# A change to a kernel

A Trainium2 kernel in raw Bass. Each change is traced through the code before it is run; then its result is given, and at the end why.

## The inputs

From the reference program:

~~~python
D_MODEL = 1024
BATCH = 1
SEQ = 2048
DEPTH = 1
DEC_BATCH = 1
DEC_SEQ = 64
PAST_LEN = 128
CHUNK = 64
ATTN_HEADS = 4
ATTN_HEAD_DIM = D_MODEL // 16
D_ATTN_QK = ATTN_HEADS * 2 * ATTN_HEAD_DIM
D_ATTN = ATTN_HEADS * 2 * ATTN_HEAD_DIM
REC_HEADS = 4
REC_KEY_DIM = D_MODEL // 8
REC_VAL_DIM = D_MODEL // 8
D_REC_K = REC_HEADS * REC_KEY_DIM
D_REC = REC_HEADS * REC_VAL_DIM
D_MIX = D_ATTN + D_REC
SPLIT_SIZES = (D_ATTN_QK, D_ATTN_QK, D_ATTN, D_ATTN, D_REC_K, D_REC_K, D_REC, D_REC)
PROJ_WIDTH = 2 * D_ATTN_QK + 2 * D_ATTN + 2 * D_REC_K + 2 * D_REC
Q_BLOCK = 128
EPS = 1e-6
ATTN_SCALE = ATTN_HEAD_DIM ** -0.5
kernel_name = 'hybrid_diffattn_hgrn2_streaming'
_drawn_inputs = setup_inputs
def setup_inputs(seed: int = 0) -> dict:
    key = jax.random.key(seed)
    ks = jax.random.split(key, 13)
    nrm = jax.random.normal
    f32 = jnp.float32
    return {
        'x_prompt': nrm(ks[0], (BATCH, SEQ, D_MODEL), f32),
        'x_sample': nrm(ks[1], (DEC_BATCH, DEC_SEQ, D_MODEL), f32),
        'cache_k': nrm(ks[2], (DEPTH, DEC_BATCH, PAST_LEN, ATTN_HEADS, 2 * ATTN_HEAD_DIM), f32),
        'cache_v': nrm(ks[3], (DEPTH, DEC_BATCH, PAST_LEN, ATTN_HEADS, 2 * ATTN_HEAD_DIM), f32),
        'state_h': 0.5 * nrm(ks[4], (DEPTH, DEC_BATCH, REC_HEADS, REC_KEY_DIM, REC_VAL_DIM), f32),
        'norm_g': 1.0 + 0.02 * nrm(ks[5], (DEPTH, D_MODEL), f32),
        'w_in': nrm(ks[6], (DEPTH, D_MODEL, PROJ_WIDTH), f32) * D_MODEL ** -0.5,
        'lambda_qk': 0.1 * nrm(ks[7], (DEPTH, 4, ATTN_HEAD_DIM), f32),
        'subln_g': 1.0 + 0.02 * nrm(ks[8], (DEPTH, 2 * ATTN_HEAD_DIM), f32),
        'rec_lb': 0.1 * nrm(ks[9], (DEPTH + 1, D_REC_K), f32),
        'rec_norm_g': 1.0 + 0.02 * nrm(ks[10], (DEPTH, REC_VAL_DIM), f32),
        'w_out': nrm(ks[11], (DEPTH, D_MIX, D_MODEL), f32) * D_MIX ** -0.5,
        'final_g': 1.0 + 0.02 * nrm(ks[12], (D_MODEL,), f32),
    }
def setup_inputs(seed=0):
    import zlib
    import numpy as np
    out = dict(_drawn_inputs(seed))
    spreads = {}
    factors = {}
    for name, (base, spread) in spreads.items():
        noise = np.random.default_rng([zlib.crc32(name.encode()), seed]).standard_normal(out[name].shape)
        drawn = base * np.exp(spread * noise) if base else spread * noise
        out[name] = jnp.asarray(drawn.astype(out[name].dtype))
    for name, factor in factors.items():
        out[name] = (out[name] * factor).astype(out[name].dtype)
    return out
~~~

## The kernel

This version passes the check below. Parts that the changes do not touch are left out, as marked.

~~~python
from contextlib import ExitStack
import numpy as np
import concourse.bass as bass
from concourse import mybir
P = 128
D_MODEL = 1024
SEQ = 2048
DEC = 64
PAST = 128
HEADS = 4
HD = 64
VD = 128
CHUNK = 64
KT = D_MODEL // P
PT = SEQ // P
NT = PT + 1
SAMPLE = NT - 1
SLOTS = NT + 1
CACHE_SLOT = PT
# ... lines 20 to 22 left out
NX = NS + 2
EPS = 1e-6
SCALE = HD ** -0.5
# ... lines 26 to 30 left out
def keys_of(t):
    if t < PT:
        return 0, P * (t + 1)
    return CACHE_SLOT * P, PAST + DEC
# ... lines 35 to 37 left out
def blocks_of(t, c):
    k0, w, _ = chunks_of(t)[c]
    return [(b, (k0 + b) // P, min(P, w - b)) for b in range(0, w, P)]
# ... lines 41 to 53 stand in the diff
def build(nc, x_prompt, x_sample, cache_k, cache_v, state_h, norm_g, w_in, lambda_qk, subln_g, rec_lb,
          rec_norm_g, w_out, final_g, y_prompt, y_sample, new_k_prompt, new_v_prompt, new_h_prompt,
          new_k_sample, new_v_sample, new_h_sample):
    f32, f32r, i32 = mybir.dt.float32, mybir.dt.float32r, mybir.dt.int32
    ALU, ACT, AX = mybir.AluOpType, mybir.ActivationFunctionType, mybir.AxisListType
    ctx = ExitStack()
    with ctx:
# ... lines 61 to 68 left out
        xs = nc.dram_tensor("xs", [NT, P, 2 * KT * P], f32).ap()
        mix = nc.dram_tensor("mix", [NT, P, 2, HEADS, VD], f32).ap()
        w_hi = sb("w_hi", [P, KT, 1024], f32r)
        w_lo = sb("w_lo", [P, KT, 1024], f32r)
        w_raw = sb("w_raw", [P, RAWRING, 1024])
        xr = sb("xr", [P, XRING, 2, KT, P], f32r)
        kp = sb("kp", [P, 2, SLOTS * P], f32r)
        vv = sb("vv", [P, SLOTS, VD])
        scores = sb("scores", [P, 2, SEQ])
        bias = sb("bias", [P, SEQ])
# ... lines 79 to 92 left out
        dd = sb("dd", [P, NX, P])
        xx = sb("xx", [P, NX, P])
# ... lines 95 to 100 left out
        state = sb("state", [P, P])
        state_s = sb("state_s", [P, P])
        mx = sb("mx", [P, 2, 2, P])
# ... lines 104 to 117 stand in the diff
        lb = sb("lb", [P, HEADS])
        oml = sb("oml", [P, HEADS])
        lbh = sb("lbh", [P, 2])
# ... lines 121 to 125 left out
        tsq = sb("tsq", [P, 2])
        tms = sb("tms", [P, 2])
        trs = sb("trs", [P, 2])
# ... lines 129 to 138 left out
        PER = dict(
            w_hi_ready=KT, w_freed=KT - 1, proj_b=NT, proj_done=NT, a_evac=NT, b_evac=NT, qk_split=NT,
# ... lines 141 to 150 left out
        PRIMED_BY = dict(gpsimd=("gates", "k_out0", "k_out1", "v_out", "mix_out0", "mix_out1", "h_out",
                                 "y_out0", "y_out1"),
                         vector=("qk_split", "pb_free", "fin_done", "qk_free", "fo_add"),
# ... lines 154 to 160 stand in the diff
            "apart", "fo_t", "fo_hi", "fo_lo", "fo_mm", "fo_add", "fo_sq", "fo_rs", "fo_y"]}
        def need(eng, h, name, n):
            eng.wait_ge(S[name], h * PER[name] + (PRIME.get(name, 0) + n))
        def apart(eng):
            eng.sem_inc(S["apart"], 1)
# ... lines 166 to 172 left out
        for t in range(NT + 1):
            if t > 0:
# ... lines 175 to 178 left out
                for part in range(2):
                    qk_use["rec", t - 1, part] = len(qk_use)
# ... lines 181 to 189 left out
        assert len(t_use) == T_USES and len(qk_use) == QK_USES and T_USES % 2 == 0 and QK_USES % 2 == 0
        XR_PER = [len(range(s, NT, XRING)) for s in range(XRING)]
        x_rows = x_prompt[0].rearrange("(t p) d -> t p d", p=P)
        y_rows = y_prompt[0].rearrange("(t p) d -> t p d", p=P)
        def flat(ap):
            return ap.rearrange("o p d -> (o p) d")
# ... lines 196 to 217 stand in the diff
                             ).then_inc(S[f"xs_out{t % XRING}"], 16)
            def x_load(t):
                slot = t % XRING
                sp.dma_start(xr[:, slot].rearrange("p a k c -> p (a k c)").bitcast(f32), xs[t]
# ... lines 222 to 230 stand in the diff
                             ).then_inc(S["const_in"], 16)
                sp.dma_start(gains2[:, 0, :], subln_g[0:1, :].to_broadcast([P, VD])).then_inc(S["const_in"], 16)
                sp.dma_start(gains2[:, 1, :], rec_norm_g[0:1, :].to_broadcast([P, VD])).then_inc(S["const_in"], 16)
# ... lines 234 to 243 stand in the diff
                sp.dma_start(mix[t, :, :, bass.ds(h, 1), :].rearrange("p b o c -> p b (o c)"),
                             mx[:, t % 2, :, :]).then_inc(S[f"mix_out{t % 2}"], 16)
                if t == PT - 1:
                    sp.dma_start(new_h_prompt[0, 0, bass.ds(h, 1)].rearrange("o d v -> (o d) v"), state[:, :]
                                 ).then_inc(S["h_out"], 16)
            def head(h, last):
                def one_head(ap):
                    return ap[:, bass.ds(h, 1), :].rearrange("t o d -> t (o d)")
                first = isinstance(h, int) and h == 0
                following = None if last else h + 1
                def raw_ahead(kt):
                    name, n = lo_of(RAWRING + kt)
# ... lines 256 to 268 stand in the diff
                        apart(sp)
                        x_load(t + 2)
                    if t == 1:
                        if first:
                            need(sp, h, "proj_done", 1)
                        sp.dma_start(kc[:, :], one_head(cache_k[0, 0])).then_inc(S["cache_in"], 16)
# ... lines 275 to 310 stand in the diff
                need(sp, h, "h_out", 32)
                apart(sp)
                need(sp, h, "v_out", 16 * NT)
                apart(sp)
# ... lines 315 to 319 left out
            apart(sp)
            need(sp, HEADS - 1, "mix_out1", 16 * ODD)
            apart(sp)
            sp.dma_start(gains[:, :], final_g.rearrange("(o d) -> o d", o=1).to_broadcast([P, D_MODEL])
                         ).then_inc(S["gains_in"], 16)
            def load_heads(i, par):
                if not (isinstance(i, int) and i == 0):
                    sp.wait_ge(S["fo_t"], 2 * i + (par - 1))
                    apart(sp)
                sp.dma_start(scores[:, 0, 1024 * par:1024 * par + 1024],
                             mix[bass.ds(2 * i + par, 1)].rearrange("o p b h c -> (o p) (b h c)")
                             ).then_inc(S[f"mixin{par}"], 16)
            def load_rows(i, par):
                sp.dma_start(scores[:, 1, 1024 * par:1024 * par + 1024], flat(x_rows[bass.ds(2 * i + par, 1)])
                             ).then_inc(S[f"rowsin{par}"], 16)
            def epi_store(i, par):
                sp.wait_ge(S["fo_y"], 2 * i + (par + 1))
                apart(sp)
# ... lines 338 to 355 left out
            sp.dma_start(scores[0:DEC, 1, 0:1024], x_sample[0]).then_inc(S["rowsin0"], 16)
            epi_store(PAIRS - 1, 1)
            sp.wait_ge(S["fo_y"], NT)
            sp.dma_start(y_sample[0], xn[0:DEC, 0, :]).then_inc(S["y_out0"], 16)
            past(sp, "y_out0", 16 * EVEN)
            apart(sp)
            past(sp, "y_out1", 16 * ODD)
            apart(sp)
            need(sp, HEADS - 1, "k_out0", 16 * EVEN)
            apart(sp)
            need(sp, HEADS - 1, "k_out1", 16 * ODD)
            apart(sp)
        @block.tensor
        def _(pe):
# ... lines 370 to 372 left out
            def x_transposes(t):
                pe.wait_ge(S["x_rows"], t + 1)
                if t >= 2:
                    need(pe, 0, "t_evac", t_use["k", t - 2] + 1)
                if t > 0:
                    pe.wait_ge(S["x_lo"], t)
                for kt in range(KT):
                    last = tr(tb[:, kt // 4, P * (kt % 4):P * (kt % 4) + P], x_norm[:, P * kt:P * kt + P],
# ... lines 381 to 387 stand in the diff
                if first:
                    pe.wait_ge(S["x_hi"], t + 1)
                    pe.wait_ge(S["x_lo"], t + 1)
                else:
                    pe.wait_ge(S[f"xr_in{slot}"], (h - 1) * (16 * XR_PER[slot]) + 16 * (t // XRING + 1))
                for b in (1, 0):
# ... lines 394 to 396 left out
                    for kt in range(KT):
                        if t == 0 and b == 1:
                            name, n = lo_of(kt)
                            need(pe, h, "w_hi_ready", kt + 1)
                            need(pe, h, name, n)
                        for part in range(2):
                            x = xr[:, slot, part, kt, :]
                            for w in ((w_hi, w_lo) if part == 0 else (w_hi,)):
                                last = mm(pab[:, b, :], x, w[:, kt, 512 * b:512 * b + 512],
                                          start=(kt == 0 and part == 0 and w is w_hi),
                                          stop=(kt == KT - 1 and part == 1))
# ... lines 408 to 414 stand in the diff
                    last.then_inc(S[("proj_done", "proj_b")[b]], 1)
                    if b == 1:
                        for c, m in units[KT - 1:]:
                            qk(h, t - 1, c, m)
            def rec_scores(h, t):
                n = P if t < PT else DEC
                need(pe, h, "k_decayed", t + 1)
                need(pe, h, "q_decayed", t + 1)
                for part, blocks in enumerate((range(1, 5), range(5, NS))):
                    u = qk_use["rec", t, part]
                    need(pe, h, "qk_free", u - 1)
                    for j, b in enumerate(blocks):
                        q = NS - 2 if b == 1 else b - 2
                        last = mm(qkb[:, u % 2, P * j:P * j + P], kl[:, b, :], ql[:, q, :], start=True, stop=True)
                last.then_inc(S["kscore_done"], 1)
                need(pe, h, "fin_done", t)
                apart(pe)
                tr(oar[0:n, 1, 256:384], kl[:, 0, 0:n], ident[:, :]).then_inc(S["kd_t"], 1)
            def rec_output(h, t):
                n = P if t < PT else DEC
# ... lines 435 to 438 left out
                if t == SAMPLE:
# ... lines 440 to 445 left out
            def attend(h, t, first):
                need(pe, h, "combined", t + 1)
                if t == SAMPLE:
# ... lines 449 to 451 left out
                if first and t + 2 < NT:
                    pe.wait_ge(S["x_lo"], t + 3)
                def transposes(c):
                    u = t_use["at", t, c]
                    need(pe, h, "t_evac", u - 1)
                    apart(pe)
                    for b, _, n in blocks_of(t, c):
                        last = tr(tb[0:n, u % 2, b:b + P], scores[:, 0, chunks[c][2] + b:chunks[c][2] + b + n],
                                  ident[:, :])
                    last.then_inc(S["at_t"], 1)
                def values(c):
# ... lines 463 to 465 left out
                    for j, (b, slot, n) in enumerate(blocks):
                        last = mm(oar[:, 0, 0:VD], at[0:n, u % 2, b:b + P], vv[0:n, slot, :],
                                  start=(c == 0 and j == 0), stop=(c == len(chunks) - 1 and j == len(blocks) - 1))
                    return last
                transposes(0)
                for c in range(len(chunks)):
                    if c + 1 < len(chunks):
                        transposes(c + 1)
# ... lines 474 to 480 stand in the diff
                need(pe, h, "nat_b", t + 1)
                tr(tb[:, u % 2, 0:P], nb[:, 0, :], ident[:, :])
                tr(tb[:, u % 2, P:2 * P], rc[:, 1, :], ident[:, :])
                tr(tb[:, u % 2, 2 * P:3 * P], nb[:, 1, :], ident[:, :]).then_inc(S["rect_t"], 1)
            def transpose_qk(h, t):
# ... lines 486 to 488 left out
                for j in range(4):
                    last = tr(tb[:, u % 2, P * j:P * j + P], qn[:, j, :].bitcast(f32), ident[:, :])
                last.then_inc(S["q_t"], 1)
                u = t_use["k", t]
                need(pe, h, "t_evac", u - 1)
                if t == SAMPLE:
                    need(pe, h, "cache_split", 1)
                    for j in range(4):
                        last = tr(tb[:, u % 2, P * j:P * j + P], qn[:, (6, 4, 7, 5)[j], :].bitcast(f32), ident[:, :])
                else:
                    for j in range(2):
                        last = tr(tb[:, u % 2, P * j:P * j + P], qn[:, 4 + j, :].bitcast(f32), ident[:, :])
                last.then_inc(S["k_t"], 1)
            def qk_units(t):
                return [(c, m) for c in range(len(chunks_of(t))) for m in range(2)]
            def qk(h, t, c, m):
# ... lines 505 to 509 left out
                for part in range(2):
                    last = mm(qkb[:, u % 2, 0:w], q2[:, m, part, :], kp[:, m, k0:k0 + w],
                              start=(part == 0), stop=(part == 1))
                last.then_inc(S["qk_done"], 1)
            def head(h, first):
# ... lines 515 to 532 left out
            def epi_transposes(i, par):
# ... lines 534 to 538 left out
                for kt in range(KT):
                    last = tr(tb[:, kt // 4, P * (kt % 4):P * (kt % 4) + P],
                              scores[:, 0, 1024 * par + P * kt:1024 * par + P * kt + P], ident[:, :])
                last.then_inc(S["fo_t"], 1)
            def epi_project(i, par):
# ... lines 544 to 546 left out
                for kt in range(KT):
                    for part in range(2):
                        x = xr[:, par, part, kt, :]
                        for w in ((w_hi, w_lo) if part == 0 else (w_hi,)):
                            for b in range(2):
                                last = mm(bank[:, b, :], x, w[:, kt, 512 * b:512 * b + 512],
                                          start=(kt == 0 and part == 0 and w is w_hi),
                                          stop=(kt == KT - 1 and part == 1))
                last.then_inc(S["fo_mm"], 1)
# ... lines 556 to 558 left out
            need(pe, HEADS, "w_hi_ready", KT)
            need(pe, HEADS, "w_lo_vec", LO_PER["w_lo_vec"])
            need(pe, HEADS, "w_lo_pool", LO_PER["w_lo_pool"])
# ... lines 562 to 569 left out
        def _(act):
            F = nc.scalar.activation
# ... lines 572 to 581 stand in the diff
                    act.wait_ge(S[f"xs_out{t % XRING}"], 16 * (t // XRING))
                F(xr[:, t % XRING, 0], tb[:, :, :], ACT.Copy).then_inc(S["x_hi"], 1)
            def split_weights(h, pieces):
                first = isinstance(h, int) and h < 0
                for kt in pieces:
                    if not first:
                        if kt < KT - 1:
# ... lines 589 to 602 stand in the diff
            F(lbw[:, 2:4, :], lbw[:, 0:2, :], ACT.Exp).then_inc(S["setup_exp"], 1)
            def copy_decayed_keys(h, t):
                n = P if t < PT else DEC
                need(act, h, "kd_t", t + 1)
                F(kd[0:n, :], oar[0:n, 1, 256:384], ACT.Copy).then_inc(S["kd_evac"], 1)
            def attention_columns(h, t):
                need(act, h, "proj_done", t + 1)
# ... lines 610 to 612 left out
                F(q_out, q_in, ACT.Copy)
                F(qn[:, 4:6, 0:HD], pa[:, P:2 * P].rearrange("p (m e) -> p m e", m=2), ACT.Copy)
                need(act, h, f"k_out{t % 2}", 16 * (t // 2))
                F(kn[:, t % 2, :], pa[:, P:2 * P], ACT.Copy)
                if t == 0:
                    need(act, h, "v_out", 0)
                F(vv[:, slot_of(t), :], pa[:, 2 * P:3 * P], ACT.Copy)
                F(zz[:, 0, :], pa[:, 3 * P:4 * P], ACT.Copy)
                F(ez[:, 0, :], pa[:, 3 * P:4 * P], ACT.Exp, scale=-1.0).then_inc(S["a_evac"], 1)
            def recurrence_columns(h, t):
                need(act, h, "proj_b", t + 1)
                pb = pab[:, 1, :]
                F(fb[:, :, :].rearrange("p g c -> p (g c)"), pb[:, 0:2 * P], ACT.Exp, scale=-1.0)
                F(vr[:, t % 2, :], pb[:, 2 * P:3 * P], ACT.Copy)
                need(act, h, "gates", t)
                F(zz[:, 1, :], pb[:, 3 * P:4 * P], ACT.Copy)
                F(ez[:, 1, :], pb[:, 3 * P:4 * P], ACT.Exp, scale=-1.0).then_inc(S["b_evac"], 1)
            def copy_weights(h, t):
                for c in range(len(chunks_of(t))):
                    if t == SAMPLE - 1:
                        split_weights(h, (c,))
# ... lines 634 to 636 left out
                    F(at[:, u % 2, 0:w], tb[:, u % 2, 0:w], ACT.Copy).then_inc(S["t_evac"], 1)
            def sum_squares(h, t):
# ... lines 639 to 641 left out
                F(junk[:, P:2 * P], oar[:, 1, 0:P], ACT.Square, accum_out=ssq[:, 1:2]).then_inc(S["sumsq"], 1)
            def copy_recurrence(h, t):
                u = t_use["rec", t]
                need(act, h, "rect_t", t + 1)
                F(lf[:, :], tb[:, u % 2, P:2 * P], ACT.Ln, scale=lbh[:, 1:2], bias=lbh[:, 0:1])
                F(qt[:, :], tb[:, u % 2, 0:P], ACT.Copy)
                F(kt_[:, :], tb[:, u % 2, 2 * P:3 * P], ACT.Copy, scale=lbh[:, 1:2]).then_inc(S["t_evac"], 1)
            def copy_qk(h, t):
                u = t_use["q", t]
                need(act, h, "q_t", t + 1)
                F(q2[:, :, :, :].rearrange("p m a c -> p (m a c)"), tb[:, u % 2, :], ACT.Copy
# ... lines 653 to 655 left out
                first, w = (slot_of(t) * P, P) if t < PT else (CACHE_SLOT * P, 2 * P)
                F(kp[:, :, first:first + w], tb[:, u % 2, 0:2 * w].rearrange("p (m c) -> p m c", m=2), ACT.Copy
                  ).then_inc(S["t_evac"], 1)
            def softmax_exp(h, t):
                n = keys_of(t)[1]
                need(act, h, "neg_max", t + 1)
                for m in range(2):
                    last = F(scores[:, m, 0:n], scores[:, m, 0:n], ACT.Exp, bias=nmx[:, m:m + 1], scale=SCALE,
                             accum_out=sums[:, m:m + 1])
                last.then_inc(S["prob_ready"], 1)
            def decay_exp(h, t):
                need(act, h, "dist_ready", t + 1)
                need(act, h, "fin_done", t)
                F(xx[:, :, :], dd[:, :, :], ACT.Exp).then_inc(S["decay_ready"], 1)
            def head(h, first):
                for t in range(NT + 1):
# ... lines 672 to 674 left out
                        recurrence_columns(h, t)
                    if t > 0 and not exp_first(t):
# ... lines 677 to 684 stand in the diff
                            need(act, h, "head_set", 1)
# ... lines 686 to 697 stand in the diff
            with act.Fori(1, HEADS) as h:
                head(h, False)
            def epi_hi(i, par):
                act.wait_ge(S["fo_t"], 2 * i + (par + 1))
                past(act, "fo_mm", 2 * i + (par - 1))
                F(xr[:, par, 0], tb[:, :, :], ACT.Copy).then_inc(S["fo_hi"], 1)
            def epi_square(i, par):
                past(act, "fo_add", 2 * i + (par + 1))
                F(junk_rows[par], scores[:, 1, 1024 * par:1024 * par + 1024], ACT.Square,
                  accum_out=tsq[:, par:par + 1]).then_inc(S["fo_sq"], 1)
# ... lines 708 to 715 left out
        def _(dve):
            v = nc.vector
            tt, stt, ts = v.tensor_tensor, v.scalar_tensor_tensor, v.tensor_scalar
            prime(dve, "vector")
            setup = [0]
            def setup_link(ins):
                setup[0] += 1
                ins.then_inc(S["vec_setup"], 1)
# ... lines 724 to 749 stand in the diff
                                       scalar=0.0, op0=ALU.mult, op1=ALU.add, accum_out=lam[:, j:j + 1]
                                       ).then_inc(S["lam_dots"], 1)
            setup_link(tt(lb[:, :], lbr[:, 0, :], lbr[:, 1, :], ALU.max))
            for r in range(2):
                tt(lbw[:, r, :], lbr[:, r, :], lb[:, :], ALU.subtract).then_inc(S["lb_shifted"], 1)
            dve.wait_ge(S["setup_exp"], 2)
            setup_link(tt(lam[:, 4:5], lam[:, 3:4], lam[:, 2:3], ALU.subtract))
            setup_link(v.tensor_scalar_add(lam[:, 5:6], lam[:, 4:5], -LAM_INIT))
            setup_link(tt(lb[:, :], lbw[:, 2, :], lbw[:, 3, :], ALU.add))
            setup_link(v.reciprocal(oml[:, :], lb[:, :]))
# ... lines 760 to 766 stand in the diff
            def link(h, ins):
                chain[0] += 1
# ... lines 769 to 775 left out
            def sum_scores(h, t):
                need(dve, h, "kscore_done", t + 1)
                for part, (a, b) in enumerate(((0, 4), (4, NS - 1))):
                    u = qk_use["rec", t, part]
                    tt(masked[:, a:b, :], qkb[:, u % 2, 0:P * (b - a)].rearrange("p (l c) -> p l c", c=P),
                       causal[:, a:b, :], ALU.mult).then_inc(S["qk_free"], 1)
# ... lines 782 to 784 left out
            def attention_columns(h, t):
# ... lines 786 to 789 left out
                tt(q_blocks[:, :, 1], q_in, q_blocks[:, :, 0].bitcast(f32), ALU.subtract)
                tt(qn[:, 4:6, HD:P], pa[:, P:2 * P].rearrange("p (m e) -> p m e", m=2),
                   qn[:, 4:6, 0:HD].bitcast(f32), ALU.subtract).then_inc(S["qk_split"], 1)
                if t == SAMPLE:
# ... lines 794 to 796 left out
                    tt(qn[:, 6:8, HD:P], k_in, qn[:, 6:8, 0:HD].bitcast(f32), ALU.subtract
                       ).then_inc(S["cache_split"], 1)
            def recurrence_columns(h, t):
# ... lines 800 to 803 left out
                tt(nb[:, 0, :], pab[:, 1, 0:P], rc[:, 0, :], ALU.mult).then_inc(S["pb_free"], 1)
                stt(nb[:, 1, :], fb[:, 1, :], FMAX, rc[:, 1, :], ALU.min, ALU.mult).then_inc(S["nat_b"], 1)
# ... lines 806 to 817 left out
            def accumulate_decay(h, t):
                need(dve, h, "t_evac", t_use["rec", t] + 1)
                v.tensor_tensor_scan(dd[:, NX - 1, :], ones[:, :], lf[:, :], 0.0, ALU.mult, ALU.add
                                     ).then_inc(S["cum_ready"], 1)
            def biased_scores(h, t):
                chunks = chunks_of(t)
                zero = SEQ - P - P * (t if t < PT else 1)
                for c, (_, w, off) in enumerate(chunks):
                    for m in range(2):
# ... lines 827 to 830 left out
                        apart(dve)
                        v.tensor_tensor_reduce(
                            out=scores[:, m, off:off + w], in0=qkb[:, u % 2, 0:w],
                            in1=bias[:, zero + off:zero + off + w], scale=1.0,
                            scalar=(mxs[:, m, c - 1:c] if c else -3e38), op0=ALU.add, op1=ALU.max,
                            accum_out=mxs[:, m, c:c + 1]).then_inc(S["qk_free"], 1)
# ... lines 837 to 839 left out
                ts(nmx[:, :], mxs[:, :, len(chunks) - 1], -SCALE, None, ALU.mult).then_inc(S["neg_max"], 1)
            def combine(h, t):
# ... lines 842 to 844 left out
                link(h, stt(cneg[:, :], sums[:, 0:1], rsum[:, 1:2], lam[:, 5:6], ALU.mult, ALU.mult))
                stt(scores[:, 0, 0:n], scores[:, 1, 0:n], cneg[:, 0:1], scores[:, 0, 0:n], ALU.mult, ALU.add
                    ).then_inc(S["combined"], 1)
            def apply_decay(h, t):
                need(dve, h, "decay_ready", t + 1)
                tt(kl[:, :, :], kt_[:, :].unsqueeze(1).to_broadcast([P, NS, P]), xx[:, 0:NS, :], ALU.mult
                   ).then_inc(S["k_decayed"], 1)
            def head(h, first):
                chain[0] = 0
                head_start(h)
# ... lines 855 to 860 stand in the diff
                        sum_scores(h, t - 1)
                    if t > 0 and not exp_first(t):
                        combine(h, t - 1)
                    if first and t + 2 < NT:
                        x_normalise(t + 2)
                    if t < NT:
# ... lines 867 to 880 stand in the diff
            head(0, True)
            with dve.Fori(1, HEADS) as h:
                head(h, False)
            assert chain[0] == PER["vec_chain"], chain[0]
            def epi_lo(i, par):
                dve.wait_ge(S["fo_hi"], 2 * i + (par + 1))
                tt(xr[:, par, 1].rearrange("p k c -> p (k c)"), tb[:, :, :].rearrange("p b c -> p (b c)"),
                   xr[:, par, 0].rearrange("p k c -> p (k c)").bitcast(f32), ALU.subtract
                   ).then_inc(S["fo_lo"], 1)
            def epi_add(i, par):
                dve.wait_ge(S[f"rowsin{par}"], 16 * i + 16)
                apart(dve)
                dve.wait_ge(S["fo_mm"], 2 * i + (par + 1 + PRIME["fo_mm"]))
                rows = scores[:, 1, 1024 * par:1024 * par + 1024]
                tt(rows, (pab, qkb)[par][:, :, :].rearrange("p b c -> p (b c)"), rows, ALU.add
                   ).then_inc(S["fo_add"], 1)
            def epi_normalise(i, par):
                dve.wait_ge(S["fo_rs"], 2 * i + (par + 1))
                past(dve, f"y_out{par}", 16 * i)
                stt(xn[:, par, :], scores[:, 1, 1024 * par:1024 * par + 1024], trs[:, par:par + 1], gains[:, :],
                    ALU.mult, ALU.mult).then_inc(S["fo_y"], 1)
            dve.wait_ge(S["gains_in"], 32)
# ... lines 903 to 913 left out
        def _(pool):
# ... lines 915 to 917 left out
            def setup_link(ins):
                setup[0] += 1
                ins.then_inc(S["pool_setup"], 1)
                pool.wait_ge(S["pool_setup"], setup[0])
            g.memset(half[:, :], -0.5)
            g.memset(ident[:, :], 0.0)
# ... lines 924 to 935 stand in the diff
                g.tensor_scalar(tms[:, par:par + 1], tsq[:, par:par + 1], 1.0 / D_MODEL, EPS, ALU.mult, ALU.add
                                ).then_inc(S[signal + "_mean"], 1)
# ... lines 938 to 952 stand in the diff
            for j, size in enumerate((BASE,) + tuple(2 * s for s in HALVES)):
                nblk = P // size
                out = causal[:, j, :].rearrange("p (b r) -> p b r", b=nblk)
                setup_link(keep(out, [[-size, nblk], [0, size]], 0, 1))
                if j == 0:
                    setup_link(keep(out, [[size, nblk], [1, size]], 0, -1))
# ... lines 959 to 964 stand in the diff
                ins.then_inc(S["pool_chain"], 1)
                need(pool, h, "pool_chain", chain[0])
            def gates(h, t):
                need(pool, h, "z_ready", t + 1)
                link(h, g.tensor_tensor(zz[:, :, :], zz[:, :, :], ez[:, :, :], ALU.mult))
                g.tensor_tensor(gate[:, t % 2, :, :], zz[:, :, :], gains2[:, :, :], ALU.mult).then_inc(S["gates"], 1)
            def apply_decay(h, t):
                need(pool, h, "decay_ready", t + 1)
                g.tensor_tensor(ql[:, :, :], qt[:, :].unsqueeze(1).to_broadcast([P, NS, P]), xx[:, NX - NS:NX, :],
                                ALU.mult).then_inc(S["q_decayed"], 1)
            def head_scales(h, t):
                need(pool, h, "sumsq", t + 1)
                apart(pool)
                link(h, g.tensor_scalar(ms[:, :], ssq[:, :], 1.0 / VD, EPS, ALU.mult, ALU.add))
                link(h, g.tensor_tensor(rs[:, :], ms[:, :], half[:, :], ALU.pow))
                g.tensor_tensor(rsa[:, :], rs[:, 0:1], rsum[:, 0:1], ALU.mult).then_inc(S["rs_ready"], 1)
            def exponents(h, t):
                n = P if t < PT else DEC
                need(pool, h, "cum_ready", t + 1)
                cum = dd[:, NX - 1, :]
                sub = ALU.subtract
                for j, s in enumerate(HALVES):
                    c = cum.rearrange("p (b a r) -> p b a r", a=2, r=s)
                    o = dd[:, 2 + j, :].rearrange("p (b a r) -> p b a r", a=2, r=s)
# ... lines 989 to 993 left out
                g.tensor_tensor(dd[:, 1, :].rearrange("p (b r) -> p b r", r=BASE), ref, c, sub)
                g.tensor_tensor(dd[:, NX - 2, :].rearrange("p (b r) -> p b r", r=BASE), c, ref, sub)
                g.tensor_tensor(dd[:, 0, 0:n], cum[:, n - 1:n].to_broadcast([P, n]), cum[:, 0:n], sub
                                ).then_inc(S["dist_ready"], 1)
            def head(h, first):
                chain[0] = 0
                for t in range(NT + 1):
                    if first and t + 2 < NT:
# ... lines 1002 to 1014 stand in the diff
            assert chain[0] == PER["pool_chain"]
            with pool.Fori(0, PAIRS) as i:
                for par in range(2):
                    row_scale("fo_sq", "fo_rs", 2 * i + (par + 1), par)
            row_scale("fo_sq", "fo_rs", NT, 0)
_INS = ["x_prompt", "x_sample", "cache_k", "cache_v", "state_h", "norm_g", "w_in", "lambda_qk", "subln_g", "rec_lb",
        "rec_norm_g", "w_out", "final_g"]
_OUTS = [(1, SEQ, D_MODEL), (1, DEC, D_MODEL), (1, 1, SEQ, HEADS, 2 * HD), (1, 1, SEQ, HEADS, VD),
         (1, 1, HEADS, VD, VD), (1, 1, DEC, HEADS, 2 * HD), (1, 1, DEC, HEADS, VD), (1, 1, HEADS, VD, VD)]
# ... lines 1024 to 1037 left out
~~~

## The check

Each version is built for the chip and then run in the instruction-level simulator with its race detector on. The run must end, and the outputs must be finite and agree with the reference within bounds. A version can fail by a data race, a semaphore race, a deadlock, NaN or inf, wrong values, a read of memory that it has not written, or a refusal by the build. The simulator fills memory that was never written with NaN and refuses most reads of bytes that still belong to an earlier tile.

## Change 1, to the kernel above

~~~diff
--- before.py
+++ after.py
@@ -41,13 +41,15 @@
 def exp_first(t):
     return t > 0 and (t == NT or len(chunks_of(t - 1)) <= 2)
 def lo_of(kt):
-    return ("w_lo_pool", LO_POOL.index(kt) + 1) if kt in LO_POOL else ("w_lo_vec", kt + 1)
+    if kt in LO_POOL:
+        return "w_lo_pool", LO_POOL.index(kt) + 1
+    return "w_lo_vec", kt + 1 - sum(j < kt for j in LO_POOL)
 NCH = sum(len(chunks_of(t)) for t in range(NT))
 T_USES = NCH + 3 * NT
 QK_USES = 2 * NCH + 2 * NT
 XRING = 3
 RAWRING = 4
-LO_POOL = (5, 6, 7)
+LO_POOL = (3, 6)
 LO_PER = dict(w_lo_vec=KT - len(LO_POOL), w_lo_pool=len(LO_POOL))
 EVEN, ODD = (NT + 1) // 2, NT // 2
 PAIRS = PT // 2
@@ -104,14 +106,20 @@
         junk = sb("junk", [P, 2 * P])
         junk_rows = (at[:, :, :].rearrange("p a c -> p (a c)"),
                      dd[:, 0:8, :].rearrange("p a c -> p (a c)"))
-        x_raw, x_norm, x_gain = (w_raw[:, j, :] for j in range(3))
-        w_raw0 = scores[:, :, :].rearrange("p m (a c) -> p (m a) c", c=1024)
+        x_raw = (w_raw[:, 0, :], w_raw[:, 3, :])
+        x_norm, x_gain = w_raw[:, 1, :], w_raw[:, 2, :]
+        w_raw0 = ([scores[:, m, 1024 * a:1024 * a + 1024] for m in range(2) for a in range(2)]
+                  + [vv[:, 8 * a:8 * a + 8, :].rearrange("p k c -> p (k c)") for a in range(2)]
+                  + [bias[:, 1024 * a:1024 * a + 1024] for a in range(2)])
+        def raw_piece(weights, kt):
+            return w_raw0[kt] if isinstance(weights, int) and weights == 0 else w_raw[:, kt % RAWRING, :]
         gains = kq[:, :, :, :].rearrange("p a n c -> p (a n c)")[:, 0:D_MODEL]
         xn = vv[:, 0:2 * KT, :].rearrange("p (a k) c -> p a (k c)", a=2)
         kc = sb("kc", [P, P])
         ident = sb("ident", [P, P])
         ones = sb("ones", [P, P])
         gains2 = sb("gains2", [P, 2, P])
+        tables = [a[:, 0:8, :].rearrange("p a c -> p (a c)").bitcast(i32) for a in (xx, dd)]
         lamv = masked[:, 0:2, :].rearrange("p a (b d) -> p (a b) d", b=2)
         lbr = sb("lbr", [P, 2, HEADS])
         lbw = sb("lbw", [P, 4, HEADS])
@@ -154,7 +162,7 @@
                          scalar=("t_evac",), tensor=("fo_mm",))
         assert sorted(PRIME) == sorted(sum(PRIMED_BY.values(), ()))
         S = {name: ctx.enter_context(nc.semaphore(name)) for name in list(PER) + [
-            "x_in", "gains_in", "const_in", "raw_in0", "raw_in1", "raw_in2", "raw_in3", "xs_out0",
+            "x_in0", "x_in1", "gains_in", "const_in", "raw_in0", "raw_in1", "raw_in2", "raw_in3", "raw_in4", "raw_in5", "raw_in6", "raw_in7", "xs_out0",
             "xs_out1", "xs_out2", "xr_in0", "xr_in1", "xr_in2", "y_out0", "y_out1", "mixin0", "mixin1", "rowsin0", "rowsin1",
             "x_sq", "x_rs", "x_rs_mean", "x_rows", "x_t", "x_hi", "x_lo", "fo_rs_mean",
             "masks_ready", "table_ready", "lam_dots", "lb_shifted", "setup_exp", "vec_setup", "pool_setup",
@@ -196,22 +204,22 @@
         @block.sync
         def _(sp):
             def raw_load(weights, kt):
-                slot = kt % RAWRING
-                place = w_raw0[:, slot, :] if isinstance(weights, int) and weights == 0 else w_raw[:, slot, :]
+                place = raw_piece(weights, kt)
                 if weights is None:
-                    sp.dma_start(place, w_out[0, kt * P:(kt + 1) * P, :]).then_inc(S[f"raw_in{slot}"], 16)
+                    sp.dma_start(place, w_out[0, kt * P:(kt + 1) * P, :]).then_inc(S[f"raw_in{kt}"], 16)
                 else:
                     rows = w_in[0, kt * P:(kt + 1) * P, :].rearrange("p (g h c) -> p g h c", g=8, h=HEADS)
                     sp.dma_start(place.rearrange("p (g c) -> p g c", g=8),
                                  rows[:, :, bass.ds(weights, 1), :].rearrange("p g o c -> p g (o c)")
-                                 ).then_inc(S[f"raw_in{slot}"], 16)
+                                 ).then_inc(S[f"raw_in{kt}"], 16)
             def rows_load(t):
-                if t > 0:
-                    sp.wait_ge(S["x_rows"], t)
+                if t > 1:
+                    sp.wait_ge(S["x_rows"], t - 1)
+                name = S[f"x_in{t % 2}"]
                 if t < PT:
-                    sp.dma_start(x_raw, x_rows[t]).then_inc(S["x_in"], 16)
+                    sp.dma_start(x_raw[t % 2], x_rows[t]).then_inc(name, 16)
                 else:
-                    sp.dma_start(x_raw[0:DEC, :], x_sample[0]).then_inc(S["x_in"], 16)
+                    sp.dma_start(x_raw[0][0:DEC, :], x_sample[0]).then_inc(name, 16)
             def xs_store(t):
                 sp.wait_ge(S["x_lo"], t + 1)
                 sp.dma_start(xs[t], xr[:, t % XRING].rearrange("p a k c -> p (a k c)").bitcast(f32)
@@ -222,9 +230,11 @@
                              ).then_inc(S[f"xr_in{slot}"], 16)
             rows_load(0)
             sp.dma_start(x_gain, norm_g[0:1, :].to_broadcast([P, D_MODEL])).then_inc(S["gains_in"], 16)
-            for kt in range(RAWRING):
+            for kt in range(2):
                 raw_load(0, kt)
             rows_load(1)
+            for kt in range(2, KT):
+                raw_load(0, kt)
             with nc.allow_non_contiguous_dma(reason="small constants"):
                 sp.dma_start(lamv[:, :, :].rearrange("p a d -> p (a d)"),
                              lambda_qk.rearrange("l a d -> l (a d)").to_broadcast([P, 4 * HD])
@@ -234,10 +244,6 @@
                 for r in range(2):
                     sp.dma_start(lbr[:, r, :], rec_lb[r].rearrange("(h d) -> d h", h=HEADS)
                                  ).then_inc(S["const_in"], 16)
-            for kt in range(RAWRING, KT):
-                name, n = lo_of(kt - RAWRING)
-                sp.wait_ge(S[name], n)
-                raw_load(0, kt)
             def mix_store(h, t):
                 need(sp, h, "fin_done", t + 1)
                 apart(sp)
@@ -256,13 +262,20 @@
                     need(sp, h, name, n)
                     apart(sp)
                     raw_load(following, kt)
+                def ahead_load(h, done, t):
+                    assert (done - 1) % XRING == t
+                    if first:
+                        sp.wait_ge(S[f"xs_out{t}"], 16 * XR_PER[t])
+                    need(sp, h, "proj_done", done)
+                    apart(sp)
+                    x_load(t)
                 for t in range(NT):
                     if first:
                         if t + 2 < NT:
                             rows_load(t + 2)
-                        if t < 2:
-                            xs_store(t)
-                        if 1 <= t < NT - 1:
+                        if t == 0:
+                            xs_store(0)
+                        if t < NT - 1:
                             xs_store(t + 1)
                     elif 1 <= t and t + 2 < NT:
                         need(sp, h, "proj_done", t)
@@ -275,36 +288,29 @@
                         sp.dma_start(vv[:, CACHE_SLOT, :], one_head(cache_v[0, 0])).then_inc(S["cache_in"], 16)
                         sp.dma_start(state_s[:, :], state_h[0, 0, bass.ds(h, 1)].rearrange("o d v -> (o d) v")
                                      ).then_inc(S["cache_in"], 16)
-                    if t == 2:
+                    if t == (SAMPLE if first else 2):
                         if first:
-                            raw_ahead(RAWRING - 1)
-                        else:
-                            for kt in range(RAWRING):
-                                raw_ahead(kt)
-                    if first and t == SAMPLE:
-                        for kt in range(RAWRING - 1):
+                            sp.wait_ge(S["x_t"], NT)
+                        for kt in range(RAWRING):
                             raw_ahead(kt)
+                    if not last and t >= NT - 2:
+                        ahead_load(h, t, 2 if t == NT - 2 else 0)
                     need(sp, h, "a_evac", t + 1)
                     apart(sp)
                     ko, vo = (new_k_prompt, new_v_prompt) if t < PT else (new_k_sample, new_v_sample)
                     r0, n = (t * P, P) if t < PT else (0, DEC)
                     sp.dma_start(one_head(ko[0, 0, r0:r0 + n]), kn[0:n, t % 2, :]).then_inc(S[f"k_out{t % 2}"], 16)
                     sp.dma_start(one_head(vo[0, 0, r0:r0 + n]), vv[0:n, slot_of(t), :]).then_inc(S["v_out"], 16)
-                    if t > 0:
+                    if 0 < t < SAMPLE:
                         mix_store(h, t - 1)
-                if first:
-                    for j in range(XRING):
-                        sp.wait_ge(S[f"xs_out{j}"], 16 * XR_PER[j])
-                if not last:
-                    need(sp, h, "proj_done", NT)
-                    apart(sp)
-                    for t in range(XRING):
-                        x_load(t)
                 for kt in range(RAWRING, KT):
                     name, n = lo_of(kt - RAWRING)
                     need(sp, h + 1, name, n)
                     apart(sp)
                     raw_load(following, kt)
+                if not last:
+                    ahead_load(h, NT, 1)
+                mix_store(h, SAMPLE - 1)
                 mix_store(h, SAMPLE)
                 sp.dma_start(new_h_sample[0, 0, bass.ds(h, 1)].rearrange("o d v -> (o d) v"), state_s[:, :]
                              ).then_inc(S["h_out"], 16)
@@ -381,7 +387,6 @@
                               ident[:, :])
                 last.then_inc(S["x_t"], 1)
             x_transposes(0)
-            x_transposes(1)
             def project(h, t, first):
                 units = qk_units(t - 1) if t > 0 else []
                 slot = t % XRING
@@ -408,7 +413,7 @@
                         if t == SAMPLE and b == 0 and kt < KT - 1:
                             last.then_inc(S["w_freed"], 1)
                         if b == 1 and kt >= 1:
-                            if first and kt == 2 and 1 <= t < NT - 1:
+                            if first and kt == (2 if t > 0 else KT - 1) and t < NT - 1:
                                 x_transposes(t + 1)
                             for c, m in units[kt - 1:kt]:
                                 qk(h, t - 1, c, m)
@@ -474,7 +479,7 @@
                     last = values(c)
                 last.then_inc(S["pv_done"], 1)
             def transpose_recurrence(h, t, first):
-                if first and t > 0 and t + 1 < NT:
+                if first and t + 1 < NT:
                     pe.wait_ge(S["x_lo"], t + 2)
                 u = t_use["rec", t]
                 need(pe, h, "t_evac", u - 1)
@@ -572,10 +577,10 @@
             prime(act, "scalar")
             nc.scalar.preload_act_table_set("natural_log_exp_and_others")
             def x_square(t):
-                act.wait_ge(S["x_in"], 16 * t + 16)
+                act.wait_ge(S[f"x_in{t % 2}"], 16 * (t // 2) + 16)
                 if t > 0:
                     act.wait_ge(S["x_t"], t)
-                F(x_norm, x_raw, ACT.Square, accum_out=tsq[:, 0:1]).then_inc(S["x_sq"], 1)
+                F(x_norm, x_raw[t % 2], ACT.Square, accum_out=tsq[:, 0:1]).then_inc(S["x_sq"], 1)
             def x_high(t):
                 act.wait_ge(S["x_t"], t + 1)
                 if t >= XRING:
@@ -589,14 +594,14 @@
                             need(act, h, "w_freed", kt + 1)
                         else:
                             need(act, h, "proj_done", NT)
-                    act.wait_ge(S[f"raw_in{kt % RAWRING}"], (h + 1) * 32 + (16 * (kt // RAWRING) + 16))
-                    F(w_hi[:, kt, :], (w_raw0 if first else w_raw)[:, kt % RAWRING, :], ACT.Copy
-                      ).then_inc(S["w_hi_ready"], 1)
+                    act.wait_ge(S[f"raw_in{kt}"], (h + 1) * 16 + 16)
+                    F(w_hi[:, kt, :], raw_piece(h + 1, kt), ACT.Copy).then_inc(S["w_hi_ready"], 1)
             x_square(0)
             x_high(0)
+            split_weights(-1, range(2))
             x_square(1)
+            split_weights(-1, range(2, KT))
             x_high(1)
-            split_weights(-1, range(KT))
             act.wait_ge(S["lam_dots"], 2)
             F(lam[:, 2:4], lam[:, 0:2], ACT.Exp).then_inc(S["setup_exp"], 1)
             act.wait_ge(S["lb_shifted"], 2)
@@ -677,8 +682,12 @@
                         softmax_exp(h, t - 1)
                     if first and t + 2 < NT:
                         x_square(t + 2)
+                    if t > SAMPLE:
+                        split_weights(h, range(4, 5))
                     if t > 0:
                         copy_decayed_keys(h, t - 1)
+                    if t > SAMPLE:
+                        split_weights(h, range(5, 6))
                     if t < NT:
                         attention_columns(h, t)
                         if t == 0:
@@ -686,12 +695,12 @@
                         copy_recurrence(h, t)
                     if t > 0:
                         copy_weights(h, t - 1)
+                        if t > SAMPLE:
+                            split_weights(h, range(6, KT))
                         sum_squares(h, t - 1)
                     if t < NT:
                         copy_qk(h, t)
                         decay_exp(h, t)
-                    if t == SAMPLE:
-                        split_weights(h, range(4, KT))
                     if first and t + 2 < NT:
                         x_high(t + 2)
             head(0, True)
@@ -724,26 +733,26 @@
                 dve.wait_ge(S["vec_setup"], setup[0])
             def x_normalise(t):
                 dve.wait_ge(S["x_rs"], t + 1)
-                stt(x_norm, x_raw, trs[:, 0:1], x_gain, ALU.mult, ALU.mult).then_inc(S["x_rows"], 1)
+                stt(x_norm, x_raw[t % 2], trs[:, 0:1], x_gain, ALU.mult, ALU.mult).then_inc(S["x_rows"], 1)
             def x_low(t):
                 dve.wait_ge(S["x_hi"], t + 1)
                 tt(xr[:, t % XRING, 1].rearrange("p k c -> p (k c)"), tb[:, :, :].rearrange("p b c -> p (b c)"),
                    xr[:, t % XRING, 0].rearrange("p k c -> p (k c)").bitcast(f32), ALU.subtract
                    ).then_inc(S["x_lo"], 1)
             def split_weights(h, pieces):
-                raw = w_raw0 if isinstance(h, int) and h < 0 else w_raw
                 for kt in pieces:
                     if kt not in LO_POOL:
                         need(dve, h + 1, "w_hi_ready", kt + 1)
-                        tt(w_lo[:, kt, :], raw[:, kt % RAWRING, :], w_hi[:, kt, :].bitcast(f32), ALU.subtract
+                        tt(w_lo[:, kt, :], raw_piece(h + 1, kt), w_hi[:, kt, :].bitcast(f32), ALU.subtract
                            ).then_inc(S["w_lo_vec"], 1)
             v.memset(ones[:, :], 1.0)
             dve.wait_ge(S["gains_in"], 16)
             x_normalise(0)
             x_low(0)
+            split_weights(-1, range(3))
             x_normalise(1)
+            split_weights(-1, range(3, KT))
             x_low(1)
-            split_weights(-1, range(KT))
             dve.wait_ge(S["const_in"], 80)
             for j in range(2):
                 v.tensor_tensor_reduce(out=nb[:, j, 0:HD], in0=lamv[:, 2 * j, :], in1=lamv[:, 2 * j + 1, :], scale=1.0,
@@ -760,7 +769,11 @@
             setup_link(tt(lb[:, :], lbw[:, 2, :], oml[:, :], ALU.mult))
             setup_link(tt(oml[:, :], lbw[:, 3, :], oml[:, :], ALU.mult))
             setup_link(ts(gains2[:, 0, :], gains2[:, 0, :], 1.0 - LAM_INIT, None, ALU.mult))
-            dve.wait_ge(S["table_ready"], 2)
+            dve.wait_ge(S["w_lo_pool"], len(LO_POOL))
+            for part in range(2):
+                dve.wait_ge(S["table_ready"], part + 1)
+                last = v.tensor_copy(bias[:, 1024 * part:1024 * part + 1024], tables[part])
+            setup_link(last)
             setup_link(stt(bias[:, :], bias[:, :], -1.0, bias[:, :], ALU.mult, ALU.min))
             v.memset(bias[0:CHUNK, SEQ - CHUNK:SEQ], MASKED).then_inc(S["vec_setup"], 1)
             chain = [0]
@@ -855,6 +868,8 @@
                 for t in range(NT + 1):
                     if exp_first(t):
                         combine(h, t - 1)
+                    if t > SAMPLE:
+                        split_weights(h, range(4, 5))
                     if t < NT:
                         recurrence_columns(h, t)
                     if t > 0:
@@ -867,14 +882,12 @@
                         attention_columns(h, t)
                         accumulate_decay(h, t)
                         gate_sigmoids(h, t)
-                    if t == SAMPLE:
-                        split_weights(h, range(4))
+                    if t >= SAMPLE:
+                        split_weights(h, range(4) if t == SAMPLE else range(5, KT))
                     if t > 0:
                         finish(h, t - 1)
                     if t < NT:
                         biased_scores(h, t)
-                    if t == SAMPLE:
-                        split_weights(h, range(4, KT))
                     if first and t + 2 < NT:
                         x_low(t + 2)
                 ts(bias[:, :], bias[:, :], 0.25, None, ALU.mult)
@@ -924,12 +937,6 @@
             setup_link(g.memset(causal[:, :, :], 1.0))
             g.affine_select(out=ident[:, :], in_=ident[:, :], compare_op=ALU.not_equal, fill=1.0, base=0,
                             pattern=[[-1, P]], channel_multiplier=1).then_inc(S["masks_ready"], 1)
-            table = xx[:, 0:8, :].rearrange("p a c -> p (a c)").bitcast(i32)
-            for part in range(2):
-                setup_link(g.iota(table, pattern=[[-2, 1024]], base=2 * (SEQ - P - 1024 * part),
-                                  channel_multiplier=2))
-                g.tensor_copy(bias[:, 1024 * part:1024 * part + 1024], table).then_inc(S["table_ready"], 1)
-                pool.wait_ge(S["table_ready"], part + 1)
             def row_scale(ready, signal, n, par):
                 pool.wait_ge(S[ready], n)
                 apart(pool)
@@ -938,15 +945,17 @@
                 pool.wait_ge(S[signal + "_mean"], n)
                 g.tensor_tensor(trs[:, par:par + 1], tms[:, par:par + 1], half[:, 0:1], ALU.pow
                                 ).then_inc(S[signal], 1)
-            def split_weights(h):
-                raw = w_raw0 if isinstance(h, int) and h < 0 else w_raw
-                for kt in LO_POOL:
+            def split_weights(h, pieces):
+                for kt in pieces:
                     need(pool, h + 1, "w_hi_ready", kt + 1)
-                    g.tensor_tensor(w_lo[:, kt, :], raw[:, kt % RAWRING, :], w_hi[:, kt, :].bitcast(f32), ALU.subtract
+                    g.tensor_tensor(w_lo[:, kt, :], raw_piece(h + 1, kt), w_hi[:, kt, :].bitcast(f32), ALU.subtract
                                     ).then_inc(S["w_lo_pool"], 1)
-            for t in range(2):
-                row_scale("x_sq", "x_rs", t + 1, 0)
-            split_weights(-1)
+            row_scale("x_sq", "x_rs", 1, 0)
+            for part in range(2):
+                g.iota(tables[part], pattern=[[-2, 1024]], base=2 * (SEQ - P - 1024 * part),
+                       channel_multiplier=2).then_inc(S["table_ready"], 1)
+            row_scale("x_sq", "x_rs", 2, 0)
+            split_weights(-1, LO_POOL[:1])
             def keep(out, pattern, base, step):
                 return g.affine_select(out=out, in_=out, compare_op=ALU.is_ge, fill=0.0, base=base,
                                        pattern=pattern, channel_multiplier=step)
@@ -959,6 +968,7 @@
                 else:
                     setup_link(keep(out, [[size, nblk], [0, size]], size // 2 - 1, -1))
                     setup_link(keep(out, [[0, nblk], [1, size]], -(size // 2), 0))
+            split_weights(-1, LO_POOL[1:])
             chain = [0]
             def link(h, ins):
                 chain[0] += 1
@@ -1002,13 +1012,13 @@
                         row_scale("x_sq", "x_rs", t + 3, 0)
                     if t < NT:
                         exponents(h, t)
+                    if t >= SAMPLE:
+                        split_weights(h, LO_POOL[:1] if t == SAMPLE else LO_POOL[1:])
                     if t > 0:
                         head_scales(h, t - 1)
                     if t < NT:
                         apply_decay(h, t)
                         gates(h, t)
-                    if t == SAMPLE:
-                        split_weights(h)
             head(0, True)
             with pool.Fori(1, HEADS) as h:
                 head(h, False)
~~~

### Trace

1. Hunks in order.
   - `lo_of` counts vector pieces; `LO_POOL=(3, 6)`.
   - `x_raw` becomes two views (`w_raw` slots 0 and 3). `w_raw0` becomes eight views: four of `scores`, two of `vv`, two of `bias`. `tables` views `xx` and `dd`.
   - Semaphores `x_in0/1` and `raw_in0..7`.
   - SP: all eight head-0 pieces load without waits; `rows_load` runs two rows deep; `xs_store` shifts; new `ahead_load`; `raw_ahead` moves; `mix_store(h, SAMPLE - 1)` goes to the tail.
   - PE: `x_transposes(1)` moves into `project(0,0)`; `transpose_recurrence` waits at t=0 too.
   - ACT, DVE and Pool: splits are spread out; the iota table goes through `tables` and DVE copies it to `bias`.

2. Piece counts. DVE issues 0,1,2,4,5,7. `kt + 1 - sum(j < kt ...)` gives 1,2,3,4,5,6 and Pool gives 3→1, 6→2. `LO_PER` is 6 and 2. `range(3)` then `range(3, KT)` keeps that order, as does `range(4)`, `range(4,5)`, `range(5,KT)` in heads. The counts match.

3. Start-up cycle?
   - ACT: square 0, high 0, hi 0–1, square 1, hi 2–7, high 1. DVE: normalise 0, low 0, lo 0–2, normalise 1, lo 4,5,7, low 1. Pool: scale 1, iotas, scale 2, lo 3, masks, lo 6.
   - `x_square(1)` needs `x_in1`≥16 and `x_t`≥1. DVE lo 2 needs `w_hi_ready` 3, which follows `x_square(1)` on ACT and needs nothing from DVE beyond normalise 0.
   - `x_high(1)` needs `x_t` 2, issued by PE at kt=7 of `project(0,0)`, b=1. PE needs `w_hi_ready` 8, `w_lo_vec` 6 and `w_lo_pool` 2, all emitted before `x_high(1)` and `x_low(1)` on their engines. The transposes need `x_rows` 2, from normalise 1. No cycle.

4. Does `x_transposes(1)` overwrite live PSUM in `tb`? For t=1 it runs `pe.wait_ge(S["x_lo"], t)`, so high 0 and low 0 have read it. The next `tb` writer, `transpose_recurrence(0,0)`, now waits `x_lo` 2. At t=15 it waits 17, the last; t=16 has no wait and needs none. At kt=7 `last` is still the matmul, because the transposes use their own local; the later `last.then_inc` signals the projection, as already happens when `qk` units follow kt=7. Some PE head lines (515–532) are left out, so that order is not shown in full.

5. Rows double buffer. `rows_load(2)` waits `x_rows` 1, so normalise 0 has read slot 0; `x_square(0)` precedes that through `x_sq` and `x_rs`. ACT waits `x_in0` at 16, 32, ..., 144 for t=0,2,...,16, and `x_in1` at 16,...,128. Only one load per semaphore is in flight. `x_norm`, `tsq` and `trs` stay single, but `x_square(t)` waits `x_t` t, which follows the normalise reading `trs`. The sample row leaves old row 14 in partitions 64–127, so no unwritten bytes are read.

6. Aliased raw pieces.
   - `vv` slots 0–15: first overwritten by ACT in `attention_columns(0,0)`, after `proj_done` 1, which PE reaches only after all `w_lo` waits. The cache DMA goes to slot 16.
   - `scores`: written after `qk_done`, later still.
   - `bias`: could Pool still be reading piece 6 when DVE writes it? `dve.wait_ge(S["w_lo_pool"], len(LO_POOL))` closes that; piece 7 was read by DVE itself before its `setup_link` waits, which cover that read, and by ACT before `w_hi_ready` 8.
   The removed SP waits protected reused slots; these eight places are distinct.

7. Tables. The iotas write distinct int32 views of 1024 elements; DVE waits `table_ready` 1 and 2. The Trainium skill says VectorE converts integers through fp32, exact below 2^24; these are a few thousand. The following `stt` waits for the second copy through `setup_link(last)`; what is visible of the first copy is the question. ScalarE/VectorE queues are strict FIFO in the skill, and a held DVE op between plus the second's full completion covers it: one intervening op and its semaphore. Later writers of `dd` and `xx` follow DVE through `cum_ready` and `dist_ready`.

8. `xs_store`: t=0 stores 0 and 1, then t+1 up to 16 at t=15. Store 1 needs `x_lo` 2 (step 3), needing only DMAs already issued. Store 2 at t=1 needs low 2, as before.

9. `ahead_load`.
   - t=15 loads row 2 into slot 2 after `proj_done` 15; that slot last held row 14. t=16 loads row 0 after 16, whose slot held row 15. The tail loads row 1 after 17.
   - Asserts: 14%3=2, 15%3=0, 16%3=1.
   - In head 0 `xs_out` waits need 5, 6 and 6 stores, all issued by then (14 at t=13, 15 at t=14, 16 at t=15).
   - Per-slot load order still matches the `xr_in` formula.

10. `w_raw` for the next head. In head 0 at t=16, `x_t` NT implies normalise 16 has read `x_raw` and `x_gain`, and the transposes have read `x_norm`. Piece counters are `(h+1)*16+16`: one load per head per semaphore. Slot reuse waits the `w_lo` of the piece before it, which follows its `w_hi`.

11. End-of-head cycle?
    - At t=16 ACT emits hi 0–3 inside `copy_weights(h,15)`; Pool waits for `w_hi_ready` 4 before `head_scales(15)`, and DVE waits `w_hi_ready` 3 before `finish(15)`. ACT needs only PE's `attend(15)` there; its `sum_squares` and `decay_exp` come after. `recurrence_columns(16)` needs `gates` 16, done by Pool at t=15.
    - At t=17 ACT's hi 4 needs `raw_in4`. SP's tail issues it after lo 0; piece 7 waits Pool's lo 3 of t=16. SP's delayed `mix_store(15)` no longer stands ahead of these. DVE's `finish(16)` writes `mx` half 0, freed by store 14 issued at SP t=15.
    - DVE's lo 4 after `combine(16)` waits `w_hi_ready` 5, which ACT emits after the softmax. Pool's lo 6 precedes `head_scales(16)`, while ACT emits hi 6–7 before `sum_squares(16)`.
    Overwriting `w_hi`/`w_lo` is held by `w_freed` or `proj_done` NT. Nothing circles.

12. No SBUF is added and semaphores grow by five; the full count is not printed. Numeric waits on `vec_setup` or `pool_setup` in unseen lines cannot be checked.

13. No fault was found. The riskiest access is DVE's table copy into `bias` while it doubles as raw pieces 6 and 7, closed by the `w_lo_pool` wait and DVE's own `setup_link` waits. The forecast is that the version passes, with a residual chance of a missed wait cycle around the split weights.

Verdict before the run: it passes the check (chance of passing: 84 in 100).

### Result

The version passed the check.

## Why change 1 passed

A near version failed with a semaphore race:

~~~text
SemaphoreRace: Activation (I-6306) waits for semaphore $152 raw_in0 >= 16, which can be met by SP (I-54) (incremented it to 16) and also by SP (I-59) (incremented it to 32): on hardware the wait may pass after either.
~~~

From that version to this one:

~~~diff
--- before.py
+++ after.py
@@ -163,5 +163,5 @@
         assert sorted(PRIME) == sorted(sum(PRIMED_BY.values(), ()))
         S = {name: ctx.enter_context(nc.semaphore(name)) for name in list(PER) + [
-            "x_in0", "x_in1", "gains_in", "const_in", "raw_in0", "raw_in1", "raw_in2", "raw_in3", "xs_out0",
+            "x_in0", "x_in1", "gains_in", "const_in", "raw_in0", "raw_in1", "raw_in2", "raw_in3", "raw_in4", "raw_in5", "raw_in6", "raw_in7", "xs_out0",
             "xs_out1", "xs_out2", "xr_in0", "xr_in1", "xr_in2", "y_out0", "y_out1", "mixin0", "mixin1", "rowsin0", "rowsin1",
             "x_sq", "x_rs", "x_rs_mean", "x_rows", "x_t", "x_hi", "x_lo", "fo_rs_mean",
@@ -205,13 +205,12 @@
         def _(sp):
             def raw_load(weights, kt):
-                slot = kt % RAWRING
                 place = raw_piece(weights, kt)
                 if weights is None:
-                    sp.dma_start(place, w_out[0, kt * P:(kt + 1) * P, :]).then_inc(S[f"raw_in{slot}"], 16)
+                    sp.dma_start(place, w_out[0, kt * P:(kt + 1) * P, :]).then_inc(S[f"raw_in{kt}"], 16)
                 else:
                     rows = w_in[0, kt * P:(kt + 1) * P, :].rearrange("p (g h c) -> p g h c", g=8, h=HEADS)
                     sp.dma_start(place.rearrange("p (g c) -> p g c", g=8),
                                  rows[:, :, bass.ds(weights, 1), :].rearrange("p g o c -> p g (o c)")
-                                 ).then_inc(S[f"raw_in{slot}"], 16)
+                                 ).then_inc(S[f"raw_in{kt}"], 16)
             def rows_load(t):
                 if t > 1:
@@ -596,5 +595,5 @@
                         else:
                             need(act, h, "proj_done", NT)
-                    act.wait_ge(S[f"raw_in{kt % RAWRING}"], (h + 1) * 32 + (16 * (kt // RAWRING) + 16))
+                    act.wait_ge(S[f"raw_in{kt}"], (h + 1) * 16 + 16)
                     F(w_hi[:, kt, :], raw_piece(h + 1, kt), ACT.Copy).then_inc(S["w_hi_ready"], 1)
             x_square(0)
~~~

The riskiest place is the start of head 0. The loop with `sp.wait_ge(S[name], n)` is gone, so `for kt in range(2, KT): raw_load(0, kt)` leaves all eight weight loads in flight with no wait between them. The buffers are distinct. What keeps the counting right is `.then_inc(S[f"raw_in{kt}"], 16)` paired with `act.wait_ge(S[f"raw_in{kt}"], (h + 1) * 16 + 16)`: one load per semaphore in head 0.

The near version kept `slot = kt % RAWRING`, so pieces 0 and 4 both raised `raw_in0`. Its message says Activation's wait for 16 can be met by I-54 (to 16) or I-59 (to 32); these are likely the loads of pieces 0 and 4. In the earlier passing kernel, piece 4 was loaded only after the `w_lo` wait for piece 0, which follows ACT's wait through `w_hi_ready`.

The rule is the message's, and the Trainium skill's DMA page agrees: two DMAs in flight on one semaphore can fill each other's count. In later heads, reloads wait for `w_lo` signals that follow the previous consumption. Harm to the near version on a chip: not run.

The trace in hindsight. The forecast was right. Step 10's "one load per head per semaphore" names the deciding fact, but only for later heads' counting; step 6 tests the buffers of the eight unguarded loads at the start, and no step tests their completion counts. Step 6 credits the removed SP waits with buffer reuse alone; they also ordered the increments of the shared `raw_in` semaphores.

Step 7 is false in "a held DVE op between": both copies use full-partition views starting at partition 0, so by the skill's held rule the second is not held. The intervening copy and `setup_link(last)` still stand. Step 11's "ACT needs only PE's `attend(15)` there" is too narrow: the splits of pieces 0–3 also wait for `w_freed`, which PE raises in `project` at t=16, and for `raw_in0` to `raw_in3` from SP.

Two other counts agree: semaphores grow by 1 + 4 = 5, and `xs_out` needs 5, 6 and 6. Steps 4 and 12 leave parts to unprinted lines. The pass settles, for the simulator, the wait-cycle doubts of steps 3 and 11.

To carry over. When a change removes waits between DMA loads to let more run at once, check the completion semaphores as well as the buffers: the removed wait may also have been ordering the increments. A load whose increment a wait does not count then needs its own semaphore, unless that increment is ordered after the wait or after the increments that the wait counts.
